# A change to a kernel

A Trainium2 kernel in Tile. Each change is traced through the code before it is run; then its result is given, and at the end why.

## The inputs

From the reference program:

~~~python
D_MODEL = 1024
BATCH = 1
SEQ = 256
DEPTH = 2
N_META = 16
N_MIXERS = 2
N_A_LAYERS = (DEPTH + 1) // 2
N_B_LAYERS = DEPTH // 2
DA_HEADS = 8
DA_HEAD_DIM = D_MODEL // (2 * DA_HEADS)
DA_V_DIM = 2 * DA_HEAD_DIM
Q_BLOCK = 128
SUBLN_EPS = 1e-5
RW_HEAD_DIM = 64
RW_HEADS = D_MODEL // RW_HEAD_DIM
RW_DECAY_LORA = 64
RW_AAA_LORA = 64
RW_GATE_LORA = 160
RW_N_MIX = 6
RW_LNX_EPS = 64e-5
D_FF = 2816
N_EXPERTS = 8
TOP_K = 2
D_FF_EXPERT = 3584
LN_EPS = 1e-5
DEEPNORM_ALPHA = (2.0 * DEPTH) ** 0.25
DEEPNORM_BETA = (8.0 * DEPTH) ** -0.25
kernel_name = 'hybrid_diffattn_rwkv7_moe_encoder'
~~~

The reference program's inputs, by name, type and shape:

~~~text
x: float32 [1, 256, 1024]
meta: float32 [16, 1024]
ln_g: float32 [2, 2, 1024]
ln_b: float32 [2, 2, 1024]
attn_w_in: float32 [1, 1024, 3072]
attn_w_o: float32 [1, 1024, 1024]
attn_lam_q1: float32 [1, 64]
attn_lam_k1: float32 [1, 64]
attn_lam_q2: float32 [1, 64]
attn_lam_k2: float32 [1, 64]
attn_subln_g: float32 [1, 128]
ffn_w_gate: float32 [1, 1024, 2816]
ffn_w_up: float32 [1, 1024, 2816]
ffn_w_down: float32 [1, 2816, 1024]
rw_mu: float32 [1, 2, 6, 1024]
rw_w_rkv: float32 [1, 3, 1024, 1024]
rw_w0: float32 [1, 2, 1024]
rw_w1: float32 [1, 2, 1024, 64]
rw_w2: float32 [1, 2, 64, 1024]
rw_a0: float32 [1, 2, 1024]
rw_a1: float32 [1, 2, 1024, 64]
rw_a2: float32 [1, 2, 64, 1024]
rw_g1: float32 [1, 1024, 160]
rw_g2: float32 [1, 160, 1024]
rw_k_k: float32 [1, 1024]
rw_k_a: float32 [1, 1024]
rw_r_k: float32 [1, 16, 64]
rw_lnx_g: float32 [1, 1024]
rw_lnx_b: float32 [1, 1024]
rw_w_o: float32 [1, 1024, 1024]
moe_w_router: float32 [1, 1024, 8]
moe_b_router: float32 [1, 8]
moe_w_gate: float32 [1, 8, 1024, 3584]
moe_w_up: float32 [1, 8, 1024, 3584]
moe_w_down: float32 [1, 8, 3584, 1024]
~~~

## The kernel

This version passes the check below. Parts that the changes do not touch are left out, as marked.

~~~python
import math
from contextlib import ExitStack
import concourse.bass as bass
import concourse.tile as tile
from concourse import mybir
F32 = mybir.dt.float32
F32R = mybir.dt.float32r
I32 = mybir.dt.int32
AF = mybir.ActivationFunctionType
OP = mybir.AluOpType
AX = mybir.AxisListType
PSUM = bass.MemoryType.PSUM
D = 1024
NF = 8
T = 272
# ... lines 16 to 18 left out
TQ = (0, 96, 176)
LAYOUT, WIDTH = {}, [0, 0, 0]
for _t, _n, _w in ((0, 'ident', 128), (0, 'ones_h', 128), (0, 'ones_d', 128), (0, 'toep', 448),
# ... lines 22 to 25 left out
def const_tables():
# ... lines 27 to 30 left out
    c['ident'] = p == r
    c['ones_d'] = np.full((128, 128), 1.0 / D)
    c['ones_h'] = np.full((128, 128), 1.0 / 128)
# ... lines 34 to 55 left out
class Trunk:
    def __init__(self, tc, I, out, dbg=None):
        self.tc, self.nc, self.I, self.out, self.dbg = tc, tc.nc, I, out, dbg or {}
        self.n_parts, self.n_loads, self.pool_every, self.wraw2 = 0, 0, 0, None
    def row_ap(self, src, offset, ap):
        return bass.AP(tensor=src.tensor, offset=src.offset + offset, ap=ap)
    def col(self, src, offset, n):
        return self.row_ap(src, offset, [[1, 128], [128, n]])
    def load(self, src, r0, kt, c0, nc_, pitch):
        self.n_loads += 1
        pool = self.wraw2 if self.wraw2 and self.n_loads % 9 > 2 else self.wraw
        raw = pool.tile([128, 2048], F32, name="w_raw")[:, :kt * nc_].rearrange("p (k c) -> p k c", k=kt)
        self.nc.sync.dma_start(raw, self.row_ap(src, r0 * pitch + c0, [[pitch, 128], [128 * pitch, kt], [1, nc_]]))
        return raw
    def parts(self, raw):
        nc = self.nc
        kt, n = raw.shape[1], raw.shape[2]
        f = lambda t: t[:, :kt * n].rearrange("p (k c) -> p k c", k=kt)
        hi = f(self.wsp.tile([128, 1024], F32R, name="w_hi"))
        lo = f(self.wsp.tile([128, 1024], F32R, name="w_lo"))
        nc.scalar.copy(hi, raw)
        self.n_parts += 1
        eng = nc.gpsimd if self.pool_every and self.n_parts % self.pool_every == 0 else nc.vector
        eng.tensor_tensor(lo, raw, hi.bitcast(F32), op=OP.subtract)
        return hi, lo
    def mm3(self, ps, wh, wl, xh, xl, start, stop):
        mm = self.nc.tensor.matmul
        mm(ps, wh, xh, start=start, stop=False)
        mm(ps, wh, xl, start=False, stop=False)
        mm(ps, wl, xh, start=False, stop=stop)
    def split(self, hi, lo, src):
        self.nc.scalar.copy(hi, src)
        self.nc.vector.tensor_tensor(lo, src, hi.bitcast(F32), op=OP.subtract)
# ... lines 89 to 92 left out
    def ln_add(self, f, ps, resid):
        nc = self.nc
        y = self.y[:, f, :]
        nc.vector.scalar_tensor_tensor(y, resid, ALPHA, ps, op0=OP.mult, op1=OP.add)
        if f == 0:
            nc.scalar.activation(self.ln_s[:, 1, :], y, AF.Square)
            nc.gpsimd.tensor_copy(self.ln_s[:, 0, :], y)
        else:
            sq = self.ln_sq.tile([128, T], F32, name="ln_q", bufs=2)
            nc.scalar.activation(sq, y, AF.Square)
            eng = nc.gpsimd if f < 6 else nc.vector
            eng.tensor_tensor(self.ln_s[:, 0, :], self.ln_s[:, 0, :], y, op=OP.add)
            eng.tensor_tensor(self.ln_s[:, 1, :], self.ln_s[:, 1, :], sq, op=OP.add)
    def ln_end(self, pool, psum, g, b, xo, hi, lo, tag):
        nc = self.nc
        ps = psum.tile([128, 2, 512], F32, name=tag, bufs=1)
# ... lines 109 to 112 left out
        nc.scalar.copy(st[:, 2, :], ps[:, 0, :T])
        nc.vector.tensor_tensor(st[:, 0, :], ps[:, 1, :T], st[:, 0, :], op=OP.subtract)
        nc.scalar.activation(st[:, 1, :], st[:, 0, :], AF.Ln, bias=self.eps_ln)
        nc.scalar.activation(st[:, 1, :], st[:, 1, :], AF.Exp, scale=-0.5)
        for f in range(NF):
            y, bf = self.y[:, f, :], b[:, f:f + 1]
            eng = nc.gpsimd if f % 2 else nc.vector
            eng.tensor_tensor(y, y, st[:, 2, :], op=OP.subtract)
        for f in range(NF):
            y, bf = self.y[:, f, :], b[:, f:f + 1]
            nc.vector.scalar_tensor_tensor(y, y, g[:, f:f + 1], st[:, 1, :], op0=OP.mult, op1=OP.mult)
            x = xo(f)
            if hi is None:
                nc.scalar.activation(x, y, AF.Identity, bias=bf)
            else:
                h, l = hi[:, f, :], lo[:, f, :]
                nc.scalar.activation(h, y, AF.Identity, bias=bf)
                nc.vector.scalar_tensor_tensor(l, y, bf, h.bitcast(F32), op0=OP.add, op1=OP.subtract)
                nc.gpsimd.tensor_tensor(x, h.bitcast(F32), l.bitcast(F32), op=OP.add)
    def constants(self, cp):
        nc, I = self.nc, self.I
        blobs = [cp.tile([128, w], F32, name=f"blob{t}") for t, w in enumerate(WIDTH[:2])]
        nc.scalar.dma_start(blobs[0], I['consts0'])
        self.late = [(blobs[1], I['consts1'])]
        self.c = {n: blobs[t][:, o:o + w] for n, (t, o, w) in LAYOUT.items() if t < 2}
        self.ident = self.c['ident']
        self.ones_d = self.c['ones_d']
        self.eps_ln = cp.tile([128, 1], F32, name="eps_ln")
        nc.vector.memset(self.eps_ln, LN_EPS)
        self.mhalf = cp.tile([128, 4], F32, name="mhalf")
        nc.vector.memset(self.mhalf, -0.5)
        self.alpha_i = cp.tile([128, 128], F32, name="alpha_i")
        self.pt = pt = cp.tile([128, 2, 128], F32, name="ptile")
        self.hkt = cp.tile([128, 2, 8], F32, name="hk")
        self.mu = pt[:, 0, 0:96].rearrange("p (n i f) -> p n i f", n=2, i=6)
        self.hw0 = pt[:, 0, 96:112]
        self.ha0 = pt[:, 0, 112:128]
        self.k_k, self.k_a, self.r_k = (pt[:, 1, 8 * i:8 * i + 8] for i in range(3))
        self.lng = pt[:, 1, 24:40].rearrange("p (j f) -> p j f", j=2)
        self.lnb = pt[:, 1, 40:56].rearrange("p (j f) -> p j f", j=2)
        self.lxg, self.lxb = pt[:, 1, 56:64], pt[:, 1, 64:72]
        self.g8 = pt[:, 1, 72:73]
        self.hk, self.ohk = self.hkt[:, 0, :], self.hkt[:, 1, :]
    def params(self, tmp, psum, tag):
        nc, I = self.nc, self.I
        rows = tmp.tile([128, 2, 128], F32, name="prow", bufs=1)
        nc.gpsimd.memset(rows[:, 1, :], 0.0)
        r = 0
        for t, n, k in ((1, 'attn_subln_g', 1), (0, 'rw_mu', 96), (0, 'rw_w0', 16), (0, 'rw_a0', 16), (1, 'rw_k_k', 8),
                        (1, 'rw_k_a', 8), (1, 'rw_r_k', 8), (1, 'ln_g', 16), (1, 'ln_b', 16), (1, 'rw_lnx_g', 8),
                        (1, 'rw_lnx_b', 8)):
            if t == 0 and n == 'rw_mu' or n == 'rw_k_k':
                r = 0
            at = 72 if n == 'attn_subln_g' else r
            nc.scalar.dma_start(rows[at:at + k, t, :], self.row_ap(I[n], 0, [[128, k], [1, 128]]))
            r += k
        ps = psum.tile([128, 2, 128], F32, name=tag, bufs=2)
        for t in range(2):
            nc.tensor.transpose(ps[:, t, :], rows[:, t, :], self.ident)
        pt = self.pt
        nc.vector.tensor_copy(pt, ps)
        nc.vector.tensor_scalar(pt[:, 0, 96:128], pt[:, 0, 96:128], 0.5, None, op0=OP.mult)
        nc.vector.tensor_scalar(self.g8, self.g8, 0.8, None, op0=OP.mult)
# ... lines 176 to 182 stand in the diff
        dist = ap_.tile([96, 3, T], F32R, name="dist", bufs=1)
        for t, q0 in enumerate(TQ):
            nc.vector.tensor_copy(dist[:, t, :], self.c['toep'][:96, 176 - q0:176 - q0 + T])
        eyes = ap_.tile([96, H, 96], F32R, name="eyes", bufs=1)
        for h in range(H):
            nc.scalar.activation(eyes[:, h, :], self.ident[:96, :96], AF.Copy, scale=-8.0 * 2.0 ** -(h + 1))
        ones_h = self.c['ones_h']
        eps = ap_.tile([128, 1], F32, name="eps_sub", bufs=1)
        nc.vector.memset(eps, 1e-5)
        g8 = self.g8
        lv = ap_.tile([128, 4, 64], F32, name="lv", bufs=1)
        for i, n in enumerate(('attn_lam_q1', 'attn_lam_k1', 'attn_lam_q2', 'attn_lam_k2')):
            nc.gpsimd.dma_start(lv[:, i, :], self.row_ap(I[n], 0, [[0, 128], [1, 64]]))
        ld = ap_.tile([128, 2], F32, name="ld", bufs=1)
        lp = ap_.tile([128, 2, 64], F32, name="lp", bufs=1)
        for i in range(2):
            nc.vector.scalar_tensor_tensor(lp[:, i, :], lv[:, 2 * i, :], 1.0, lv[:, 2 * i + 1, :],
                                           op0=OP.mult, op1=OP.mult, accum_out=ld[:, i:i + 1])
        nc.scalar.activation(ld, ld, AF.Exp)
# ... lines 202 to 290 stand in the diff
        with ExitStack() as stack:
            lp = stack.enter_context(tc.tile_pool(name="l0", bufs=1))
            xh = lp.tile([128, NF, T], F32R, name="xh")
            xl = lp.tile([128, NF, T], F32R, name="xl")
            oh = lp.tile([128, NF, T], F32R, name="oh")
            ol = lp.tile([128, NF, T], F32R, name="ol")
            self.ln_begin(lp)
            psum = stack.enter_context(tc.tile_pool(name="l0p", bufs=1, space=PSUM))
            acc_i = [0]
            def acc():
                acc_i[0] += 1
                tag, n = (("pj", 3), ("pt", 2), ("pj", 3), ("pt", 2), ("pj", 3))[acc_i[0] % 5]
                return psum.tile([128, 512], F32, name=tag, bufs=n)[:, :T]
            with tc.tile_pool(name="att", bufs=2) as ap_:
                xa = self.y.rearrange("p f t -> p (f t)")[:, :2 * D].rearrange("p (i d) -> p i d", i=2)
                xm = ap_.tile([16, D], F32, name="xm", bufs=1)
                nc.sync.dma_start(xa[:, 0, :], self.row_ap(I['x'], 0, [[D, 128], [1, D]]))
                nc.sync.dma_start(xm, self.row_ap(I['meta'], 0, [[D, 16], [1, D]]))
                nc.sync.dma_start(xa[:, 1, :], self.row_ap(I['x'], 128 * D, [[D, 128], [1, D]]))
                for f in range(NF):
                    ps = psum.tile([128, T], F32, name="pj", bufs=3)
                    fs = slice(f * 128, f * 128 + 128)
                    nc.tensor.transpose(ps[:, 0:16], xm[:, fs], self.ident[:16, :16])
                    for i in range(2):
# ... lines 315 to 335 stand in the diff
                    NH = 22
                    hh = fp.tile([128, NH, T], F32R, name="hh")
                    hl = fp.tile([128, NH, T], F32R, name="hl")
                    for c in range(11):
                        rg = self.load(I['ffn_w_gate'], 0, NF, c * 256, 256, 2816)
                        ru = self.load(I['ffn_w_up'], 0, NF, c * 256, 256, 2816)
                        ws = [(self.parts(rg[:, :, j * 128:j * 128 + 128]), self.parts(ru[:, :, j * 128:j * 128 + 128]))
                              for j in range(2)]
                        pss = [[acc() for _ in range(2)] for _ in range(2)]
                        for js in (((0, 1),) if c == 0 else ((0,), (1,))):
                            for k in range(NF):
                                for j in js:
                                    for i in range(2):
                                        w = ws[j][i]
                                        self.mm3(pss[j][i], w[0][:, k, :], w[1][:, k, :], xh[:, k, :], xl[:, k, :],
                                                 k == 0, k == NF - 1)
                        for j in range(2):
                            s = fp.tile([128, T], F32, name="ff_s", bufs=2)
                            nc.scalar.activation(s, pss[j][0], AF.Silu)
                            nc.vector.tensor_tensor(s, s, pss[j][1], op=OP.mult)
                            self.split(hh[:, 2 * c + j, :], hl[:, 2 * c + j, :], s)
                    nc.scalar.preload_act_table_set('natural_log_exp_and_others')
                    for f2 in range(4):
                        pss = [acc() for _ in range(2)]
                        for k0, kn in ((0, 8), (8, 8), (16, 6)):
                            raw = self.load(I['ffn_w_down'], k0 * 128, kn, f2 * 256, 256, D)
                            for j in range(2):
                                wh, wl = self.parts(raw[:, :, j * 128:j * 128 + 128])
                                for k in range(kn):
                                    kk = k0 + k
                                    self.mm3(pss[j], wh[:, k, :], wl[:, k, :], hh[:, kk, :], hl[:, kk, :],
                                             kk == 0, kk == NH - 1)
                        for j in range(2):
                            self.ln_add(2 * f2 + j, pss[j], xT[:, 2 * f2 + j, 1:T + 1])
                self.ln_end(lp, psum, self.lng[:, 1, :], self.lnb[:, 1, :], lambda f: xT[:, f, 1:T + 1], None, None, "ps_s")
                self.debug('h2', xT)
    def debug(self, name, xT):
        if name in self.dbg:
            for f in range(NF):
                self.nc.sync.dma_start(self.dbg[name][f], xT[:, f, 1:T + 1])
    def mixed(self, mp, i, split, to=None, t0=0):
        nc = self.nc
        res = []
        for f in range(NF):
            t = mp.tile([128, T], F32, name="mix_t", bufs=2)
            nc.vector.scalar_tensor_tensor(t, self.dxp[:, f, :], self.mu[:, 0, i, f:f + 1], self.xT[:, f, 1:T + 1],
                                           op0=OP.mult, op1=OP.add)
            if not split:
                o = to(f) if to else mp.tile([128, T], F32, name="mix_o", bufs=8)
                if f % 2:
                    nc.vector.scalar_tensor_tensor(o, self.dxn[:, f, t0:], self.mu[:, 1, i, f:f + 1], t[:, t0:],
                                                   op0=OP.mult, op1=OP.add)
                    res.append(o)
                    continue
                a = mp.tile([128, T], F32, name="mix_a", bufs=2)
                nc.scalar.activation(a, self.dxn[:, f, :], AF.Copy, scale=self.mu[:, 1, i, f:f + 1])
                nc.gpsimd.tensor_tensor(o, a[:, t0:], t[:, t0:], op=OP.add)
                res.append(o)
                continue
            nc.vector.scalar_tensor_tensor(t, self.dxn[:, f, :], self.mu[:, 1, i, f:f + 1], t, op0=OP.mult, op1=OP.add)
            h = mp.tile([128, T], F32R, name="mix_h", bufs=8)
            l = mp.tile([128, T], F32R, name="mix_l", bufs=8)
            self.split(h, l, t)
            res.append((h, l))
        return res
    def projections(self, lp, mp, psum):
        nc, I = self.nc, self.I
        xT = self.xT
        self.dxp = mp.tile([128, NF, T], F32, name="dxp")
        self.dxn = mp.tile([128, NF, T], F32, name="dxn")
        for f in range(NF):
            nc.vector.tensor_tensor(self.dxp[:, f, :], xT[:, f, 0:T], xT[:, f, 1:T + 1], op=OP.subtract)
            nc.gpsimd.tensor_tensor(self.dxn[:, f, :], xT[:, f, 2:T + 2], xT[:, f, 1:T + 1], op=OP.subtract)
        self.kT = lp.tile([128, NF, T], F32, name="kT")
        self.kk = lp.tile([128, NF, T], F32, name="kk")
        pss = psum.tile([16, T], F32, name="pss", bufs=1)
# ... lines 412 to 414 left out
        for c in range(4):
            raw = self.load(I['rw_w_rkv'], D, NF, c * 256, 256, D)
            for j in range(2):
                f = 2 * c + j
                wh, wl = self.parts(raw[:, :, j * 128:j * 128 + 128])
                ps = psum.tile([128, T], F32, name="pj")
                for k in range(NF):
                    self.mm3(ps, wh[:, k, :], wl[:, k, :], xs[k][0], xs[k][1], k == 0, k == NF - 1)
                nc.scalar.copy(self.kT[:, f, :], ps)
                q = mp.tile([128, T], F32, name="k_sq", bufs=2)
                nc.scalar.activation(q, ps, AF.Square, scale=self.k_k[:, f:f + 1])
                nc.tensor.matmul(pss, self.c['sel'][:, 16 * f:16 * f + 16], q, start=f == 0, stop=f == NF - 1)
# ... lines 427 to 430 left out
        for i, n, dst in ((3, 'rw_w1', self.tw), (4, 'rw_a1', self.ta)):
            xs = self.mixed(mp, i, False)
            w = self.wraw.tile([128, 2048], F32, name="w_raw")[:, :1024].rearrange("p (k d r) -> p k d r", k=NF, d=2)
            for d in range(2):
                nc.sync.dma_start(w[:, :, d, :], self.row_ap(I[n], d * D * 64, [[64, 128], [64 * 128, NF], [1, 64]]))
            ps = psum.tile([128, T], F32, name="pj")
            for k in range(NF):
                nc.tensor.matmul(ps, w[:, k].rearrange("p d r -> p (d r)"), xs[k], start=k == 0, stop=k == NF - 1)
            for d in range(2):
                s = slice(64 * d, 64 * d + 64)
                nc.scalar.activation(dst[s, d, :], ps[s], AF.Tanh if i == 3 else AF.Copy)
# ... lines 442 to 445 left out
        nc.scalar.activation(rn, pss, AF.Sqrt)
        nc.vector.tensor_scalar(rn, rn, 1e-12, None, op0=OP.max)
        nc.vector.reciprocal(rn, rn)
        for f in range(NF):
            ps = psum.tile([128, T], F32, name="pj")
# ... lines 451 to 454 left out
    def rv(self, sp, psum, f, S):
        nc = self.nc
        if f % 2 == 0:
            self.w_rv = [self.load(self.I['rw_w_rkv'], i * D, NF, f * 128, 256, D) for i in (0, 2)]
            self.w2a2 = sp.tile([128, 2, 256], F32, name="w2a2")
            for i, n in enumerate(('rw_w2', 'rw_a2')):
                nc.scalar.dma_start(self.w2a2[:, i, :], self.row_ap(self.I[n], f * 128, [[D, 128], [1, 256]]))
        S['w2'], S['a2'] = (self.w2a2[:, i, f % 2 * 128:f % 2 * 128 + 128] for i in range(2))
        S['r'] = sp.tile([128, T], F32, name="rT")
        S['v'] = sp.tile([128, T], F32, name="vT", bufs=3)
        for i, dst in enumerate((S['r'], S['v'])):
# ... lines 466 to 469 left out
            nc.scalar.copy(dst, ps)
    def gates(self, sp, psum):
        nc, I = self.nc, self.I
# ... lines 473 to 475 left out
        for h, (a, n) in enumerate(((0, 128), (128, 32))):
# ... lines 477 to 479 left out
            nc.scalar.activation(tg[:n, h, :], ps[:n, :256], AF.Tanh, scale=0.5)
            nc.vector.tensor_scalar(tg[:n, h, :], tg[:n, h, :], 0.5, 0.5, op0=OP.mult, op1=OP.add)
        g2 = self.wraw.tile([128, 2048], F32, name="w_raw").rearrange("p (h c) -> p h c", h=2)
        nc.sync.dma_start(g2[:, 0, :], self.row_ap(I['rw_g2'], 0, [[D, 128], [1, D]]))
        nc.sync.dma_start(g2[:32, 1, :], self.row_ap(I['rw_g2'], 128 * D, [[D, 32], [1, D]]))
        for f in range(NF):
            ps = psum.tile([128, T], F32, name="pf", bufs=1)
            fs = slice(f * 128, f * 128 + 128)
            nc.tensor.matmul(ps[:, :256], g2[:, 0, fs], tg[:, 0, :], start=True, stop=False)
            nc.tensor.matmul(ps[:, :256], g2[:32, 1, fs], tg[:32, 1, :], start=False, stop=True)
            nc.scalar.copy(self.gT[:, f, :], ps[:, :256])
    def scan_consts(self, sp):
# ... lines 492 to 497 left out
        self.X = [sp.tile([128, 4, 192], F32, name=f"X{i}", bufs=1) for i in range(6)]
# ... lines 499 to 504 left out
        for t in self.BK + self.X[0:2]:
            nc.vector.memset(t, 0.0)
    def bank(self, psum, tag="pi"):
        return psum.tile([128, 512], F32, name=tag, bufs=2)
    def prep(self, sp, psum, f, S):
        nc = self.nc
        LO, HI = slice(0, 64), slice(64, 128)
        kk, kT, rT, vT = self.kk[:, f, :], self.kT[:, f, :], S['r'], S['v']
# ... lines 513 to 518 left out
        S['X'], S['GA'], S['TK'], kds = [], [], [], []
        QC = S['QC'] = sp.tile([128, 8, 64], F32, name="QC")
        QD = S['QD'] = sp.tile([128, 9, 16], F32, name="QD")
        for d in range(2):
            ps = self.bank(psum, "pa")[:, :T]
            nc.tensor.matmul(ps, S['w2'], self.tw[:, d, :], start=True, stop=True)
            th = sp.tile([128, T], F32, name="th", bufs=1)
            nc.scalar.activation(th, ps, AF.Tanh, bias=self.hw0[:, 8 * d + f:8 * d + f + 1], scale=0.5)
            u = self.u[d]
            aux.tensor_scalar(m4(u, 1, 65), tok(th), 1.0, None, op0=OP.add)
            if d == 0:
                nc.gpsimd.tensor_scalar(u[:, 1:17], th[:, 0:16], 1.0, None, op0=OP.add)
            cs = sp.tile([128, 277], F32, name="cs", bufs=1)
            nc.vector.tensor_tensor_scan(cs, self.c['seg'], u, 0.0, op0=OP.mult, op1=OP.add)
            em = sp.tile([128, 277], F32, name="em", bufs=2)
            ep = sp.tile([128, 277], F32, name="ep", bufs=2)
            nc.scalar.activation(em, cs, AF.Exp, scale=-CD)
            nc.scalar.activation(ep, cs, AF.Exp, scale=CD)
# ... lines 537 to 542 left out
            ps = self.bank(psum, "pa")[:, :T]
            nc.tensor.matmul(ps, S['a2'], self.ta[:, d, :], start=True, stop=True)
            ta = sp.tile([128, T], F32, name="ta_")
            nc.scalar.activation(ta, ps, AF.Tanh, bias=self.ha0[:, 8 * d + f:8 * d + f + 1], scale=0.5)
            kd = sp.tile([128, T], F32, name="kd")
            nc.scalar.activation(kd, ta, AF.Identity, bias=self.ohk[:, f:f + 1], scale=self.hk[:, f:f + 1])
            aux.tensor_tensor(kd, kd, kT, op=OP.mult)
            kds.append(kd)
            nc.vector.scalar_tensor_tensor(ta, ta, 1.0, kk, op0=OP.add, op1=OP.mult)
            BK, X = self.BK[d], self.X[f % 3 * 2 + d]
# ... lines 553 to 557 left out
            aux.tensor_tensor(X[LO, :, 0:64], tok(kk)[LO], p_a[LO], op=OP.mult)
            nc.vector.tensor_tensor(X[:, :, 64:128], tok(rT), p_r, op=OP.mult)
            aux.tensor_tensor(X[HI, :, 128:192], tok(kk)[HI], p_a[HI], op=OP.mult)
# ... lines 561 to 566 left out
            if d == 1:
                pq = self.bank(psum, "pa").rearrange("p (c j) -> p c j", c=8)
                for c in range(4):
                    nc.tensor.matmul(pq[LO, c, :], X[:, c, 0:64], BK[:, c, 0, 0:64], start=True, stop=True)
                    nc.tensor.matmul(pq[HI, c, :], X[:, c, 128:192], BK[:, c, 1, 64:128], start=True, stop=True)
                gm = self.c['gmask'][:, 0:64].unsqueeze(1).to_broadcast([128, 4, 64])
                nc.vector.tensor_tensor(QC[:, 4:8, :], pq[:, 0:4, :], gm, op=OP.mult)
            strict, incl = (self.c['gmask'][:, 192 * d + o:192 * d + o + 64].unsqueeze(1).to_broadcast([128, 4, 64]) for o in (0, 64))
            for h, s, o in ((0, LO, HI), (1, HI, LO)):
                pg = self.bank(psum, "pa").rearrange("p (c a) -> p c a", c=4)
                for c in range(4):
                    nc.tensor.matmul(pg[:, c, :], BK[:, c, h, :], X[:, c, 64 * h:64 * h + 128], start=True, stop=True)
                al, rh = pg[:, :, 64 * h:64 * h + 64], pg[:, :, 64 - 64 * h:128 - 64 * h]
                if d == 0:
                    nc.vector.tensor_tensor(QC[s, 0:4, :], al[s], strict[s], op=OP.mult)
                nc.vector.tensor_tensor(X[o, :, 128 * h:128 * h + 64], al[o], strict[o], op=OP.mult)
                nc.vector.tensor_tensor(GA[:, :, h, :], rh, incl, op=OP.mult)
            for h, s in ((0, LO), (1, HI)):
                pt = self.bank(psum, "pa")[:, :256].rearrange("p (c j) -> p c j", c=4)
                for c in range(4):
                    nc.tensor.transpose(pt[:, c, :], BK[s, c, h, :], self.ident[s, s])
                nc.scalar.copy(TK[:, :, h, :], pt)
            S['X'].append(X)
            S['GA'].append(GA)
            S['TK'].append(TK)
# ... lines 592 to 594 left out
        for h, s in ((0, LO), (1, HI)):
            pg = self.bank(psum, "pa")
            nc.tensor.matmul(pg[:, 0:16], bkm[s, 64 * h:64 * h + 128], xm[s, h, 64 * h:64 * h + 16], start=True, stop=True)
            nc.tensor.transpose(pg[:, 64:128], bkm[s, 64 * h:64 * h + 128], self.ident[s, s])
            nc.vector.tensor_tensor(gsm[:, h, :], pg[:, 0:16], fm, op=OP.mult)
            nc.scalar.copy(tkm[:, h, :], pg[:, 64:128])
# ... lines 601 to 606 left out
        nc.gpsimd.tensor_tensor(b, kds[0][:, NMETA:], kds[1][:, NMETA:], op=OP.add)
        nc.vector.scalar_tensor_tensor(b, b, self.r_k[:, f:f + 1], rT[:, NMETA:], op0=OP.mult, op1=OP.mult)
        ps = self.bank(psum, "pa")
        nc.tensor.matmul(ps[:, :256], self.c['bones'], b, start=True, stop=True)
        S['bv'] = bv = sp.tile([128, 256], F32, name="bv", bufs=3)
        nc.vector.tensor_tensor(bv, ps[:, :256], vT[:, NMETA:], op=OP.mult)
    def values(self, sp, psum, f, S):
        nc = self.nc
        LO, HI = slice(0, 64), slice(64, 128)
        vT, rm = S['v'], self.rm[f % 2]
        R = S['R'] = sp.tile([128, 4, 2, 2, 64], F32, name="R")
        pv = self.bank(psum)[:, :320].rearrange("p (c j) -> p c j", c=5)
        for c in range(5):
            t0, n = (NMETA + 64 * c, 64) if c < 4 else (0, 16)
            nc.tensor.transpose(pv[0:n, c, :], vT[HI, t0:t0 + n], self.ident[HI, HI])
            nc.tensor.matmul(pv[64:64 + n, c, :], vT[LO, t0:t0 + n], self.ident[LO, LO], start=True, stop=True)
        for h, s in ((0, HI), (1, LO)):
            nc.scalar.copy(R[s, :, :, h, :], pv[s, 0:4, :].unsqueeze(2).to_broadcast([64, 4, 2, 64]))
            nc.vector.tensor_copy(rm[s.start:s.start + 16, h, :], pv[s.start:s.start + 16, 4, :])
        nc.gpsimd.memset(R[LO, 3, 1, 0, :], 0.0)
        nc.gpsimd.memset(R[HI, 3, 1, 1, :], 0.0)
    def inverse(self, sp, psum, S):
# ... lines 629 to 634 left out
        nc.vector.tensor_reduce(QD[:, 0:8, :], pr.rearrange("p q b i -> p q i b"), axis=AX.X, op=OP.add)
        H = ((0, slice(0, 64)), (1, slice(64, 128)))
        QL, RT, TF = self.QL, self.RT, S['TF']
        for h, s in H:
# ... lines 639 to 641 left out
        for i in range(15, 0, -1):
# ... lines 643 to 645 left out
            nc.vector.tensor_tensor(TD[:, :, i:16], TD[:, :, i:16], b, op=OP.add)
# ... lines 647 to 655 left out
        ps = self.bank(psum).rearrange("p (q j) -> p q j", q=8)
        for q in range(8):
            for h, s in H:
                nc.tensor.matmul(ps[s, q, :], QL[:, q, h, :], TT[:, q, :], start=True, stop=True)
        for h, s in H:
            nc.scalar.copy(RT[s, :, h, :], ps[s])
        ps = self.bank(psum).rearrange("p (q j) -> p q j", q=8)
        for q in range(8):
            for h, s in H:
                nc.tensor.matmul(ps[s, q, :], RT[:, q, h, :], T16[:, q, :], start=True, stop=True)
        nc.vector.tensor_tensor(T16, T16, ps, op=OP.add)
        TB = sp.tile([128, 512], F32, name="inv_s").rearrange("p (q j) -> p q j", q=8)
        nc.vector.transpose(flat(TB), flat(T16))
        for h, s in H:
            nc.scalar.copy(TF[s, 0:4, h, :], T16[s, 0:4, :])
            nc.scalar.copy(TF[s, 4:8, h, :], TB[s, 4:8, :])
        ps = self.bank(psum)[:, :256].rearrange("p (q j) -> p q j", q=8)
        A, B = slice(0, 32), slice(32, 64)
        for q in range(8):
            for h in range(2):
                a, b = slice(64 * h, 64 * h + 32), slice(64 * h + 32, 64 * h + 64)
                nc.tensor.matmul(ps[b, q, :], QC[a, q, B], TB[a, q, A], start=True, stop=True)
        R2 = sp.tile([128, 8, 32], F32, name="inv_r2", bufs=1)
        for h in range(2):
            b = slice(64 * h + 32, 64 * h + 64)
            nc.scalar.copy(R2[b], ps[b])
        ps = self.bank(psum)[:, :256].rearrange("p (q j) -> p q j", q=8)
        for q in range(8):
            for h in range(2):
                a, b = slice(64 * h, 64 * h + 32), slice(64 * h + 32, 64 * h + 64)
# ... lines 686 to 689 left out
        for h in range(2):
            a, b = slice(64 * h, 64 * h + 32), slice(64 * h + 32, 64 * h + 64)
            nc.vector.tensor_copy(TF[a, 0:4, h, B], ps[a, 0:4, :])
            nc.scalar.copy(TF[b, 4:8, h, A], ps[b, 4:8, :])
    def chain(self, sp, psum, f, S):
        nc = self.nc
        xm, rm, R, tkm = self.xm[f % 3], self.rm[f % 2], S['R'], S['tkm']
        LO, HI = slice(0, 64), slice(64, 128)
# ... lines 698 to 702 left out
        def state(d, c, pc, keep):
            for h, s in heads:
# ... lines 705 to 707 left out
                else:
                    nc.vector.scalar_tensor_tensor(R[s, c, d, h, :], pc[s, 2, :], e, Zk[d][s], op0=OP.mult, op1=OP.add)
# ... lines 710 to 713 left out
        nc.scalar.copy(wm, pc[:, 0, :])
        for s in (LO, HI):
            nc.tensor.matmul(pc[s, 1, :], S['Tm'][s, :], wm[s, :], start=True, stop=True)
        nc.scalar.copy(rm[LO, 0, :], pc[LO, 1, :])
# ... lines 718 to 721 left out
        py = psum.tile([128, 4, 2, 64], F32, name="py", bufs=1)
        for i in range(4):
            cs = (i, 3 - i)
            pcs = [steps(d) for d in range(2)]
            for d in range(2):
                for h, s in heads:
                    nc.tensor.matmul(pcs[d][s, 0, :], S['X'][d][:, cs[d], 128 * h:128 * h + 64], R[:, cs[d], d, h, :],
                                     start=True, stop=True)
            for d in range(2):
                for h, s in heads:
                    nc.tensor.matmul(py[s, cs[d], d, :], S['X'][d][s, cs[d], 64:128], R[s, cs[d], d, h, :], start=d == 0,
                                     stop=False)
            W = sp.tile([128, 2, 64], F32, name="W")
            for d in range(2):
                nc.scalar.copy(W[:, d, :], pcs[d][:, 0, :])
            for d in range(2):
                if i < 3 and (i or not d):
                    Zk[d] = sp.tile([128, 64], F32, name=f"Zk{d}")
                    for h, s in heads:
                        nc.scalar.activation(Zk[d][s], R[s, cs[d], d, h, :], AF.Copy, scale=pend[s, d, cs[d] - d:cs[d] - d + 1])
            for d in range(2):
                for h, s in heads:
                    nc.tensor.matmul(pcs[d][s, 1, :], S['TF'][:, 4 * d + cs[d], h, :], W[:, d, :], start=True, stop=True)
            for d in range(2):
                nc.scalar.copy(R[LO, cs[d], d, 0, :], pcs[d][LO, 1, :])
# ... lines 747 to 758 left out
    def outputs(self, sp, py):
        Y = sp.tile([128, 4, 64], F32, name="Y", bufs=1)
        self.nc.scalar.copy(Y, py[:, :, 0, :])
        self.nc.vector.tensor_tensor(Y, Y, py[:, :, 1, :], op=OP.add)
        return Y
    def norm(self, sp, psum, f, Y, bv):
        nc = self.nc
        LO, HI = slice(0, 64), slice(64, 128)
        st = sp.tile([128, 3, 4], F32, name="gn_s")
        nc.vector.tensor_reduce(st[:, 0, :], Y, axis=AX.X, op=OP.add)
        nc.vector.tensor_scalar(st[:, 0, :], st[:, 0, :], 1.0 / 64, None, op0=OP.mult)
        nc.gpsimd.tensor_tensor(Y, Y, st[:, 0, :].unsqueeze(2).to_broadcast([128, 4, 64]), op=OP.subtract)
        sq = sp.tile([128, 256], F32, name="tmp").rearrange("p (c j) -> p c j", c=4)
        nc.scalar.activation(sq, Y, AF.Square)
        nc.vector.tensor_reduce(st[:, 1, :], sq, axis=AX.X, op=OP.add)
        nc.vector.tensor_scalar(st[:, 1, :], st[:, 1, :], 1.0 / 64, 64e-5, op0=OP.mult, op1=OP.add)
        nc.gpsimd.tensor_tensor(st[:, 2, :], st[:, 1, :], self.mhalf, op=OP.pow)
        nc.vector.tensor_tensor(Y, Y, st[:, 2, :].unsqueeze(2).to_broadcast([128, 4, 64]), op=OP.mult)
        pt = self.bank(psum)
        for c in range(4):
            nc.tensor.transpose(pt[LO, 64 * c:64 * c + 64], Y[LO, c, :], self.ident[LO, LO])
            nc.tensor.matmul(pt[HI, 64 * c:64 * c + 64], Y[HI, c, :], self.ident[HI, HI], start=True, stop=True)
        o = sp.tile([128, 256], F32, name="tmp")
        nc.scalar.activation(o, pt[:, :256], AF.Identity, scale=self.lxg[:, f:f + 1], bias=self.lxb[:, f:f + 1])
        nc.gpsimd.tensor_tensor(o, o, bv, op=OP.add)
# ... lines 784 to 786 left out
    def rwkv(self, psums):
        tc, nc, I = self.tc, self.nc, self.I
        with tc.tile_pool(name="l1", bufs=1) as lp:
            with tc.tile_pool(name="wsp", bufs=4) as self.wsp, tc.tile_pool(name="mix", bufs=1) as mp, tc.tile_pool(name="mixp", bufs=4, space=PSUM) as psum:
                self.projections(lp, mp, psum)
            psum = psums.enter_context(tc.tile_pool(name="scanp", bufs=1, space=PSUM))
            with tc.tile_pool(name="scan", bufs=2) as sp:
                self.scan_consts(sp)
                S = [{} for _ in range(NF)]
                self.rv(sp, psum, 0, S[0])
                self.prep(sp, psum, 0, S[0])
                for t in [self.QL, self.RT, self.TF[0]] + self.X[2:]:
# ... lines 799 to 820 left out
    def out_begin(self, psum):
        nc = self.nc
        tags = (("pa", 2), ("pa", 2), ("pf", 1), ("pi", 2))
        acc = [psum.tile([128, 512], F32, name=n, bufs=b) for n, b in tags]
        self.acc = [acc[0:2], acc[2:4]]
# ... lines 826 to 870 left out
        nc, I = self.nc, self.I
# ... lines 872 to 895 left out
            pl = psum.tile([128, 8], F32, name="py", bufs=1)
# ... lines 897 to 903 left out
        nc.vector.tensor_reduce(m, lg, axis=AX.X, op=OP.max)
# ... lines 905 to 907 left out
        nc.vector.tensor_reduce(m, p, axis=AX.X, op=OP.add)
# ... lines 909 to 921 left out
        nc.vector.tensor_reduce(rank, cmp, axis=AX.X, op=OP.add)
# ... lines 923 to 926 left out
        nc.vector.tensor_reduce(m, p, axis=AX.X, op=OP.add)
        nc.vector.reciprocal(m, m)
        nc.vector.tensor_tensor(self.gate, p, m.unsqueeze(2).to_broadcast([128, 2, 8]), op=OP.mult)
        pp = psum.tile([128, 3, 8], F32, name="py", bufs=1)
        nc.tensor.matmul(pp[:, 0, :], self.c['before'], self.sel[:, 0, :], start=True, stop=True)
        nc.tensor.matmul(pp[:, 1, :], self.c['one'], self.sel[:, 0, :], start=True, stop=False)
        nc.tensor.matmul(pp[:, 1, :], self.c['before'], self.sel[:, 1, :], start=False, stop=True)
# ... lines 934 to 954 left out
        for i, src in enumerate((self.h3h, self.h3l)):
            x = mp.tile([128, NF, 128], F32R, name=f"xe{i}")
            for q in range(2):
                ps = psum.tile([128, 4, 128], F32, name="pt", bufs=2)
# ... lines 959 to 968 left out
        ps = psum.tile([128, 4, 128], F32, name="pt", bufs=2)
# ... lines 970 to 973 left out
    def halves(self, src, r0, kt, c0, n, pitch):
        raw = self.load(src, r0, kt, c0, n, pitch)
        step = 1024 // n
        return [self.parts(raw[:, i:i + step, :]) for i in range(0, kt, step)]
    def gate_up(self, mp, psum, xe, wsrc, between=None):
# ... lines 979 to 994 left out
    def hidden(self, mp, psum, s):
        nc = self.nc
        pt = psum.tile([128, 4, 128], F32, name="pt", bufs=2)
# ... lines 998 to 1019 left out
                ps = psum.tile([128, 512], F32, name="pt", bufs=2)
# ... lines 1021 to 1025 left out
    def finish(self, mp, psum, n, hid, src, pd, lists):
        e, j = divmod(n, 7)
        if j == 0:
            pd[e] = [psum.tile([128, 512], F32, name=f"pd{q}", bufs=2) for q in range(2)]
        self.down(hid, src(e, j), pd[e], j == 0, j == 6)
        if j == 6:
            self.combine(mp, psum, e, pd.pop(e), lists.pop(e)[1])
    def moe(self, ep, psums, scanp):
        tc, nc, I = self.tc, self.nc, self.I
# ... lines 1035 to 1037 left out
        with tc.tile_pool(name="wsp", bufs=5) as self.wsp, tc.tile_pool(name="wraw2", bufs=6) as self.wraw2, \
                tc.tile_pool(name="moe", bufs=2) as mp, ExitStack() as ps:
# ... lines 1040 to 1042 left out
            def src(e, j):
# ... lines 1044 to 1067 left out
            with tc.If(most > 128):
                for e in range(8):
                    xe, os = self.gather(mp, psum, e, 128)
                    acc = mp.tile([128, 2, 512], F32, name="acc", bufs=1)
                    nc.vector.memset(acc, 0.0)
                    with tc.For_i(0, 7, 1) as j:
                        pd = [psum.tile([128, 512], F32, name=f"pd{q}", bufs=2) for q in range(2)]
                        def dyn(kind, half):
                            raw = self.wraw.tile([128, 2048], F32, name="w_raw")
# ... lines 1077 to 1098 left out
    def build(self):
        tc, nc = self.tc, self.nc
        only = self.dbg.get('only')
        with tc.tile_pool(name="consts", bufs=1) as cp, tc.tile_pool(name="wraw", bufs=3) as self.wraw:
            self.constants(cp)
            if 'h2in' in self.I or 'tmoin' in self.I:
                with tc.tile_pool(name="cps", bufs=1, space=PSUM) as psum, tc.tile_pool(name="ctmp", bufs=1) as tmp:
# ... lines 1106 to 1110 left out
            xT = self.xT = self.act.tile([128, NF, T + 2], F32, name="xT")
# ... lines 1112 to 1116 left out
            elif 'tmoin' not in self.I:
                with tc.tile_pool(name="wsp", bufs=6) as self.wsp:
# ... lines 1119 to 1141 left out
def trunk(tc, I, out, dbg=None):
# ... lines 1143 to 1147 left out
def kernel(**inputs):
# ... lines 1149 to 1152 left out
    arrays, I = {}, {}
    given = {n: inputs[n] for n in _INS}
    given.update(const_tables())
    for n, a in given.items():
        a = np.ascontiguousarray(np.asarray(a))
        arrays[f"in_{n}_dram"] = a
        I[n] = nc.dram_tensor(f"in_{n}_dram", a.shape, mybir.dt.from_np(a.dtype), kind="ExternalInput").ap()
# ... lines 1160 to 1164 left out
~~~

## The check

Each version is built for the chip and then run in the instruction-level simulator with its race detector on. The run must end, and the outputs must be finite and agree with the reference within bounds. A version can fail by a data race, a semaphore race, a deadlock, NaN or inf, wrong values, a read of memory that it has not written, or a refusal by the build. The simulator fills memory that was never written with NaN and refuses most reads of bytes that still belong to an earlier tile. Tile gives a tile its slot at its first write; tiles of one tag take their slots in the order in which the code first writes them, while other ready work may be reordered; a deadlock over slots is found when the kernel is built.

## Change 1, to the kernel above

~~~diff
--- before.py
+++ after.py
@@ -176,7 +176,7 @@
         nc.vector.tensor_scalar(self.hkt[:, 0, :], self.k_a, 0.5, None, op0=OP.mult)
         nc.vector.tensor_scalar(self.alpha_i, self.ident, ALPHA, None, op0=OP.mult)
         nc.vector.tensor_scalar(self.hkt[:, 1, :], self.k_a, -0.5, 1.0, op0=OP.mult, op1=OP.add)
-    def attention(self, ap_, psum, xT, xh, xl, oh, ol):
+    def attention(self, ap_, psum, xT, xh, xl, oh, ol, fill):
         tc, nc, I = self.tc, self.nc, self.I
         w_in, H = I['attn_w_in'], 8
         nc.scalar.preload_act_table_set('natural_log_exp_and_others')
@@ -202,89 +202,117 @@
         nlam = ap_.tile([128, 1], F32, name="nlam", bufs=1)
         nc.vector.tensor_scalar(nlam, ld[:, 1:2], ld[:, 0:1], -0.2, op0=OP.subtract, op1=OP.add)
         raws, W = {}, {}
-        def weights(h):
+        def weights(h, i):
             if h % 2 == 0:
-                for i in range(3):
-                    raws[i] = self.load(w_in, 0, NF, i * D + h * 128, 256, 3 * D)
+                raws[i] = self.load(w_in, 0, NF, i * D + h * 128, 256, 3 * D)
             c0 = (h % 2) * 128
-            W[h] = [self.parts(raws[i][:, :, c0:c0 + 128]) for i in range(3)]
-        weights(0)
-        for h in range(H):
-            pq = []
-            for i in range(3):
-                ps = psum.tile([128, T], F32, name="pj", bufs=3)
-                wh, wl = W[h][i]
-                for k in range(NF):
-                    self.mm3(ps, wh[:, k, :], wl[:, k, :], xh[:, k, :], xl[:, k, :], k == 0, k == NF - 1)
-                pq.append(ps)
-            if h == 0:
-                self.params(ap_, psum, "pt")
-                for dst, src in self.late:
-                    nc.scalar.dma_start(dst, src)
-            if h + 1 < H:
-                weights(h + 1)
-            ps = pq[0]
-            A = ap_.tile([128, 2, T], F32R, name="att_q")
-            for c in range(2):
-                s, o = slice(64 * c, 64 * c + 64), slice(64 - 64 * c, 128 - 64 * c)
-                nc.scalar.copy(A[s, c, :], ps[s])
-                nc.vector.tensor_tensor(A[o, c, :], ps[s], A[s, c, :].bitcast(F32), op=OP.subtract)
-            ps = pq[1]
-            KH = ap_.tile([128, 2, T], F32R, name="att_kh")
-            KL = ap_.tile([128, T], F32R, name="att_kl")
-            for c in range(2):
-                s, o = slice(64 * c, 64 * c + 64), slice(64 - 64 * c, 128 - 64 * c)
-                nc.scalar.copy(KH[s, c, :], ps[s])
-                nc.scalar.copy(KH[o, c, :], ps[s])
-                nc.vector.tensor_tensor(KL[s, :], ps[s], KH[s, c, :].bitcast(F32), op=OP.subtract)
-            vT = ap_.tile([128, T], F32, name="att_v")
-            nc.scalar.copy(vT, pq[2])
+            W[h, i] = self.parts(raws[i][:, :, c0:c0 + 128])
+        H0 = {h: {} for h in range(H)}
+        def project(h, i):
+            ps = psum.tile([128, T], F32, name="pj", bufs=3)
+            wh, wl = W.pop((h, i))
+            for k in range(NF):
+                self.mm3(ps, wh[:, k, :], wl[:, k, :], xh[:, k, :], xl[:, k, :], k == 0, k == NF - 1)
+            s_, o_ = ((slice(64 * c, 64 * c + 64) for c in range(2)), (slice(64 - 64 * c, 128 - 64 * c) for c in range(2)))
+            if i == 0:
+                A = H0[h]['A'] = ap_.tile([128, 2, T], F32R, name="att_q")
+                for c, (s, o) in enumerate(zip(s_, o_)):
+                    nc.scalar.copy(A[s, c, :], ps[s])
+                    nc.vector.tensor_tensor(A[o, c, :], ps[s], A[s, c, :].bitcast(F32), op=OP.subtract)
+            elif i == 1:
+                KH = H0[h]['KH'] = ap_.tile([128, 2, T], F32R, name="att_kh")
+                KL = H0[h]['KL'] = ap_.tile([128, T], F32R, name="att_kl")
+                for c, (s, o) in enumerate(zip(s_, o_)):
+                    nc.scalar.copy(KH[s, c, :], ps[s])
+                    nc.scalar.copy(KH[o, c, :], ps[s])
+                    nc.vector.tensor_tensor(KL[s, :], ps[s], KH[s, c, :].bitcast(F32), op=OP.subtract)
+            else:
+                vT = H0[h]['vT'] = ap_.tile([128, T], F32, name="att_v")
+                nc.scalar.copy(vT, ps)
+        def values(h):
             pv = psum.tile([96, 3, 128], F32, name="pt", bufs=2)
             for t, k0 in enumerate(TQ):
-                nc.tensor.transpose(pv[:, t, :], vT[:, k0:k0 + 96], self.ident)
-            vh = ap_.tile([96, 3, 128], F32R, name="att_vh")
-            vl = ap_.tile([96, 3, 128], F32R, name="att_vl")
+                nc.tensor.transpose(pv[:, t, :], H0[h]['vT'][:, k0:k0 + 96], self.ident)
+            vh = H0[h]['vh'] = ap_.tile([96, 3, 128], F32R, name="att_vh")
+            vl = H0[h]['vl'] = ap_.tile([96, 3, 128], F32R, name="att_vl")
             self.split(vh, vl, pv)
             nc.gpsimd.memset(vh[0:16, 2, :].bitcast(F32), 0.0)
             nc.gpsimd.memset(vl[0:16, 2, :].bitcast(F32), 0.0)
-            aTh = ap_.tile([96, 3, T], F32R, name="att_ah")
-            aTl = ap_.tile([96, 3, T], F32R, name="att_al")
-            for t, q0 in enumerate(TQ):
-                sc = psum.tile([96, 2, 512], F32, name="ps_s", bufs=1)
-                for c in range(2):
-                    q = A[:, c, q0:q0 + 96]
-                    nc.tensor.matmul(sc[:, c, :T], q, KH[:, c, :], start=True, stop=False)
-                    nc.tensor.matmul(sc[:, c, :T], A[64 * c:64 * c + 64, c, q0:q0 + 96], KL[64 * c:64 * c + 64, :], start=False,
-                                     stop=False)
-                    nc.tensor.matmul(sc[:, c, :T], eyes[:, h, :], dist[:, t, :], start=False, stop=True)
-                m = ap_.tile([96, 6], F32, name="att_m", bufs=3)
-                nc.vector.tensor_reduce(m[:, 0:2], sc[:, :, :T], axis=AX.X, op=OP.max)
-                nc.vector.tensor_scalar(m[:, 0:2], m[:, 0:2], -0.125, None, op0=OP.mult)
-                p = ap_.tile([96, 2, T], F32, name="att_p", bufs=3)
-                for c in range(2):
-                    nc.scalar.activation(p[:, c, :], sc[:, c, :T], AF.Exp, bias=m[:, c:c + 1], scale=0.125,
-                                         accum_out=m[:, 2 + c:3 + c])
-                nc.vector.reciprocal(m[:, 4:6], m[:, 2:4])
-                nc.vector.tensor_scalar(p[:, 1, :], p[:, 1, :], m[:, 5:6], nlam[:96], op0=OP.mult, op1=OP.mult)
-                nc.vector.scalar_tensor_tensor(p[:, 0, :], p[:, 0, :], m[:, 4:5], p[:, 1, :],
-                                               op0=OP.mult, op1=OP.add)
-                pa = psum.tile([96, 3, 128], F32, name="pt", bufs=2)
-                for j, k0 in enumerate(TQ):
-                    nc.tensor.transpose(pa[:, j, :96], p[:, 0, k0:k0 + 96], self.ident[:96, :96])
-                self.split(aTh[:, :, q0:q0 + 96], aTl[:, :, q0:q0 + 96], pa[:, :, :96])
-            po = psum.tile([128, T], F32, name="po", bufs=1)
+            H0[h]['aT'] = [ap_.tile([96, 3, T], F32R, name="att_" + n) for n in ("ah", "al")]
+            H0[h]['p'] = {}
+        def scores(h, t):
+            q0 = TQ[t]
+            A, KH, KL = (H0[h][n] for n in ('A', 'KH', 'KL'))
+            sc = psum.tile([96, 2, 512], F32, name="ps_s", bufs=1)
+            for c in range(2):
+                nc.tensor.matmul(sc[:, c, :T], A[:, c, q0:q0 + 96], KH[:, c, :], start=True, stop=False)
+                nc.tensor.matmul(sc[:, c, :T], A[64 * c:64 * c + 64, c, q0:q0 + 96], KL[64 * c:64 * c + 64, :], start=False,
+                                 stop=False)
+                nc.tensor.matmul(sc[:, c, :T], eyes[:, h, :], dist[:, t, :], start=False, stop=True)
+            m = ap_.tile([96, 6], F32, name="att_m", bufs=3)
+            nc.vector.tensor_reduce(m[:, 0:2], sc[:, :, :T], axis=AX.X, op=OP.max)
+            nc.vector.tensor_scalar(m[:, 0:2], m[:, 0:2], -0.125, None, op0=OP.mult)
+            p = H0[h, t] = ap_.tile([96, 2, T], F32, name="att_p", bufs=3)
+            for c in range(2):
+                nc.scalar.activation(p[:, c, :], sc[:, c, :T], AF.Exp, bias=m[:, c:c + 1], scale=0.125,
+                                     accum_out=m[:, 2 + c:3 + c])
+            nc.vector.reciprocal(m[:, 4:6], m[:, 2:4])
+            nc.vector.tensor_scalar(p[:, 1, :], p[:, 1, :], m[:, 5:6], nlam[:96], op0=OP.mult, op1=OP.mult)
+            nc.vector.scalar_tensor_tensor(p[:, 0, :], p[:, 0, :], m[:, 4:5], p[:, 1, :], op0=OP.mult, op1=OP.add)
+        def turn(h, t):
+            q0 = TQ[t]
+            p = H0.pop((h, t))
+            pa = psum.tile([96, 3, 128], F32, name="pt", bufs=2)
+            for j, k0 in enumerate(TQ):
+                nc.tensor.transpose(pa[:, j, :96], p[:, 0, k0:k0 + 96], self.ident[:96, :96])
+            aTh, aTl = H0[h]['aT']
+            self.split(aTh[:, :, q0:q0 + 96], aTl[:, :, q0:q0 + 96], pa[:, :, :96])
+        def weigh(h):
+            po = H0[h]['po'] = psum.tile([128, T], F32, name="po", bufs=1)
+            (aTh, aTl), vh, vl = (H0[h][n] for n in ('aT', 'vh', 'vl'))
             for j in range(3):
                 self.mm3(po, vh[:, j, :], vl[:, j, :], aTh[:, j, :], aTl[:, j, :], j == 0, j == 2)
-            sq = ap_.tile([128, T], F32, name="att_sq")
+            sq = H0[h]['sq'] = ap_.tile([128, T], F32, name="att_sq")
             nc.scalar.activation(sq, po, AF.Square)
+        def finish(h):
             pm = psum.tile([128, T], F32, name="pt", bufs=2)
-            nc.tensor.matmul(pm, ones_h, sq, start=True, stop=True)
+            nc.tensor.matmul(pm, ones_h, H0[h]['sq'], start=True, stop=True)
             rs = ap_.tile([128, T], F32, name="att_rs")
             nc.scalar.activation(rs, pm, AF.Ln, bias=eps)
             nc.scalar.activation(rs, rs, AF.Exp, scale=-0.5)
             o = ap_.tile([128, T], F32, name="att_o")
-            nc.vector.scalar_tensor_tensor(o, po, g8, rs, op0=OP.mult, op1=OP.mult)
+            nc.vector.scalar_tensor_tensor(o, H0[h]['po'], g8, rs, op0=OP.mult, op1=OP.mult)
             self.split(oh[:, h, :], ol[:, h, :], o)
+            H0[h] = None
+        for i in range(3):
+            weights(0, i)
+        for i in range(3):
+            project(0, i)
+            weights(1, i)
+        self.params(ap_, psum, "pt")
+        for dst, src in self.late:
+            nc.scalar.dma_start(dst, src)
+        for h in range(H):
+            nxt = h + 1 < H
+            for i in range(3):
+                scores(h, i)
+                if i == 0:
+                    if h:
+                        weigh(h - 1)
+                    values(h)
+                else:
+                    turn(h, i - 1)
+                if nxt:
+                    project(h + 1, i)
+                    if h + 2 < H:
+                        weights(h + 2, i)
+                else:
+                    fill(i)
+                if i == 0 and h:
+                    finish(h - 1)
+            turn(h, 2)
+        weigh(H - 1)
+        finish(H - 1)
     def layer0(self):
         tc, nc, I = self.tc, self.nc, self.I
         xT = self.xT
@@ -315,21 +343,29 @@
                         nc.tensor.transpose(ps[:, 16 + 128 * i:144 + 128 * i], xa[:, i, fs], self.ident)
                     self.split(xh[:, f, :], xl[:, f, :], ps)
                     nc.gpsimd.tensor_tensor(xT[:, f, 1:T + 1], xh[:, f, :].bitcast(F32), xl[:, f, :].bitcast(F32), op=OP.add)
-                self.attention(ap_, psum, xT, xh, xl, oh, ol)
+                ws, pss = {}, {}
+                def out_weights(f):
+                    if f % 2 == 0:
+                        ws['raw'] = self.load(I['attn_w_o'], 0, NF, f * 128, 256, D)
+                    ws[f] = self.parts(ws['raw'][:, :, f % 2 * 128:f % 2 * 128 + 128])
+                def out_sum(f, ks):
+                    for k in ks:
+                        self.mm3(pss[f], ws[f][0][:, k, :], ws[f][1][:, k, :], oh[:, k, :], ol[:, k, :],
+                                 k == 0, k == NF - 1)
+                def fill(f):
+                    out_weights(f)
+                    pss[f] = psum.tile([128, T], F32, name="pj", bufs=3)
+                    out_sum(f, range(NF - 1 - (f == 0)))
+                self.attention(ap_, psum, xT, xh, xl, oh, ol, fill)
+                for f in range(3):
+                    out_sum(f, range(NF - 1 - (f == 0), NF))
+                    self.ln_add(f, pss[f], xT[:, f, 1:T + 1])
+                for f in range(3, NF):
+                    out_weights(f)
+                    pss[f] = acc()
+                    out_sum(f, range(NF))
+                    self.ln_add(f, pss[f], xT[:, f, 1:T + 1])
             if True:
-                for fg in ((0, 1, 2), (3, 4, 5), (6, 7)):
-                    ws = {}
-                    for f in fg:
-                        if f % 2 == 0:
-                            raw = self.load(I['attn_w_o'], 0, NF, f * 128, 256, D)
-                        ws[f] = self.parts(raw[:, :, f % 2 * 128:f % 2 * 128 + 128])
-                    pss = {f: acc() for f in fg}
-                    for k in range(NF):
-                        for f in fg:
-                            self.mm3(pss[f], ws[f][0][:, k, :], ws[f][1][:, k, :], oh[:, k, :], ol[:, k, :],
-                                     k == 0, k == NF - 1)
-                    for f in fg:
-                        self.ln_add(f, pss[f], xT[:, f, 1:T + 1])
                 self.ln_end(lp, psum, self.lng[:, 0, :], self.lnb[:, 0, :], lambda f: xT[:, f, 1:T + 1], xh, xl, "ps_s")
                 self.debug('h1', xT)
                 with tc.tile_pool(name="ffn", bufs=1) as fp:
~~~

### Trace

**Step 1: the hunks in order.**
- `attention` gains a parameter `fill`.
- `weights(h)` becomes `weights(h, i)`. It touches `w_raw` (3 slots), `w_hi`/`w_lo` (6 slots each) and the keys of `W`.
- The head body is cut into `project`, `values`, `scores`, `turn`, `weigh` and `finish`. They touch PSUM tags `pj` 3, `pt` 2, `ps_s` 1, `po` 1, the `att_*` SBUF tags, and the dict `H0`.
- `params` and the late constant load still stand after all three projections of head 0, now also after `weights(1, i)`.
- A new driver loop overlaps head h's scores with projections of h+1, weights of h+2 and the tail of h-1.
- In `layer0`, the output projection for f = 0..2 begins inside attention through `fill`. Its remaining terms and f = 3..7 run inside the `att` pool, one f at a time. The old grouped loop goes, and so do its eight `acc()` calls.

**Step 2: raw weights.** Is `raws[i]` replaced before its odd head has used it? The prologue loads `raws[0..2]` with `weights(0, i)`, then `weights(1, i)` reads columns 128:256 of each. At h=0, `weights(2, 0)` loads a fresh `w_raw`; the previous owner was last read by `weights(1, 0)`, written earlier. At h=1, `weights(3, i)` takes no load and reads the `raws[i]` of head 2. At h=5, `weights(7, i)` is the last, using loads made at h=4. Three live raws meet three slots, and every replaced one has all its readers earlier in the text.

**Step 3: split weights.** The prologue's `weights(0, i)` calls make 3 pairs. Each `project` pops one before the next `weights` makes one, so 3 pairs are pending against 6 slots. During h=6 `project(7, 0..2)` pops the last keys and `h + 2 < H` is false, so `W` is empty. At h=7 `fill(0..2)` makes three pairs that live past attention: 3 of 6. Afterwards `out_weights(3)` to `(7)` each make one, used up by the next `out_sum`. There is no slot cycle.

**Step 4: operand tiles with 2 slots.** `project(1, 0)` writes `att_q` while head 0 still has scores t=1,2 to do. A(0) and A(1) fit two slots. A(2) is first written at h=1 after `scores(1, 0)`; its slot belonged to A(0), last read in `scores(0, 2)`. `att_kh` and `att_kl` follow the same count at i=1. `att_v` of head 1 is written at the end of h=0, and `values(0)` read head 0's copy at i=0. `att_vh`/`att_vl`: `weigh(h - 1)` stands before `values(h)`, so at most two are live. `att_ah`/`att_al` are first written by `turn(h, 0)`, after `weigh(h - 1)`. `att_sq` of h-1 is read by `finish(h - 1)` in the same trip.

**Step 5: scores and dictionary.** `scores(h, t)` stores p under `(h, t)` and `turn(h, t)` pops it: at i=1 `turn(h, 0)`, at i=2 `turn(h, 1)`, then `turn(h, 2)`. At most two p tiles are live for three slots. `H0[h]['aT']` is made by `values(h)` at i=0, ahead of `turn(h, 0)` at i=1. `H0[h] = None` comes in `finish(h)`, and nothing later indexes h. The generators `s_` and `o_` are consumed once by one `zip`; i=2 leaves them alone. The column ranges written by `turn` are 0:96, 96:192 and 176:272, covering all 272 before `weigh`; the overlap rewrites the same queries.

**Step 6: PSUM banks.** 3 `pj` + 2 `pt` + 2 for `ps_s` + 1 `po` = 8, the eight banks. `po` of h-1 is written in trip h by `weigh(h - 1)` and last read in that trip by `finish(h - 1)`, before trip h+1 writes `po` again. `pt` order in a trip is `values`, `pm`, then three `pa`; each is drained by copies whose targets have free slots. `project` drains its `pj` on the spot. Could a lone slot close a cycle? `ps_s` is drained by the reduce and the Exp calls into `att_p`, whose slot was released by an earlier `turn`. It does not.

**Step 7: the partial output sums.** Is an unfinished head read? At h=7, i=0, `fill(0)` runs before `finish(6)`; its range is `NF - 1 - 1` = 6, so k=0..5, and `finish(5)` ran in trip 6. `fill(1)` and `fill(2)` run after `finish(6)` and use k=0..6. The rest: f=0 takes `range(6, 8)`, f=1,2 take `range(7, 8)`, after `finish(7)`. Each f gets k=0..7 once, with start at k=0 and stop at k=7.

**Step 8: open groups.** Three groups stay open while scores, transposes and `weigh` use start flags. The Trainium skill (PSUM page) says a `first_mm` clears bits over its own 2 KiB bank in the written quadrants only. The open sums each hold a whole `pj` bank, and trip 7 calls no `project`, so no other start reaches those banks. The three `pj` slots are all held, yet nothing before the closing `out_sum` asks for a fourth.

**Step 9: the acc rotation.** The counter is now 5 after layer norm 1 input, rather than 8. Calls 1..5 give `pt`, `pj`, `pt`, `pj`, `pj` for f=3..7. `pj` comes free after `ln_add` of f=0..2. In the FFN, c=0 takes calls 6..9: `pt`, `pj`, `pt`, `pj`. c=1 gives `pj`, `pt`, `pj`, `pt`; c=2 gives `pj`, `pj`, `pt`, `pj`. Any four in the five-cycle hold at most 3 `pj` and 2 `pt`, and first writes follow allocation order. The shifted phase fits.

**Step 10: weight reuse in `layer0`.** `fill(0)` loads columns 0:256, `fill(1)` takes the upper half, `fill(2)` loads 256:512, and `out_weights(3)` uses that same `ws['raw']`. No load comes between. f=4 and f=6 load anew.

**Step 11: the alias on `self.y`.** `xa` is a view of `self.y`, which `ln_add` overwrites. Its only printed readers are the input transposes before attention, and the view is of the same tile, so dependencies are tracked. `ln_add` is first called after attention, with f=0 initialising `ln_s` before f=1 adds to it. `ln_q` is now used while `att` is open; `ln_begin` and its pool are left out, though it receives `lp`, opened outside both phases. No `att` tag grows.

**Step 12: params.** `g8` is scaled in `params`, which stands before the driver loop; its first reader is `finish(0)` at h=1. `alpha_i` and the layer norm vectors are later still. `prow` and one `pt` tile are used while no other `pt` is live. Scores need only `toep` and `ident`, of the first blob.

**Step 13: operands.** The copies, subtracts, matmuls and memsets keep their engines and partition slices. GpSimd gets no PSUM operand: its memsets are to `vh` and `vl`, in SBUF. `po` is the single PSUM input of the final scale. All values come from engines that the old body used.

**Step 14: weighing.** No fault was found. The riskiest new access is `fill(0)` reading `oh` before head 6 is finished; `out_sum(f, range(NF - 1 - (f == 0)))` closes it by stopping at k=5. The remaining doubt is the space used by `ln_q` beside `att`, since `ln_begin`, which picks its pool, is left out. The forecast is a pass.

Verdict before the run: it passes the check (chance of passing: 90 in 100).

### Result

The version passed the check.

## Why change 1 passed

A near version read memory that it had not written, or went out of bounds:

~~~text
RuntimeError: Attempt to read data for sbuf tensor oh_85 (id: 16) accessed memory that's uninitialized
~~~

From that version to this one:

~~~diff
--- before.py
+++ after.py
@@ -356,8 +356,8 @@
                     out_weights(f)
                     pss[f] = psum.tile([128, T], F32, name="pj", bufs=3)
-                    out_sum(f, range(NF - 1))
+                    out_sum(f, range(NF - 1 - (f == 0)))
                 self.attention(ap_, psum, xT, xh, xl, oh, ol, fill)
                 for f in range(3):
-                    out_sum(f, (NF - 1,))
+                    out_sum(f, range(NF - 1 - (f == 0), NF))
                     self.ln_add(f, pss[f], xT[:, f, 1:T + 1])
                 for f in range(3, NF):
~~~

The place most likely to break is the early output projection. In trip 7 at i=0 the order is `scores`, `weigh(h - 1)`, `values(h)`, `fill(0)`, and only then `finish(h - 1)`. So when `fill(0)` runs, `oh` and `ol` hold heads 0 to 5; `finish(6)` has yet to write `oh[:, 6, :]`. Here `out_sum(f, range(NF - 1 - (f == 0)))` gives `range(6)` for f=0, so k stops at 5. `fill(1)` and `fill(2)` follow `finish(6)` and may take k=0..6. After `finish(7)`, `range(NF - 1 - (f == 0), NF)` adds k=6,7 for f=0 and k=7 for f=1,2. Each sum gets k=0..7 once, with one start and one stop.

The near version had `out_sum(f, range(NF - 1))`, so `fill(0)` issued the k=6 matmuls before any write of head 6. Its message names `oh_85` as uninitialized; it prints neither the head nor the term, but the differing lines move only the k=6 term of f=0 out of `fill(0)`, and with that the version passed, so that is the read. The deciding rule comes from the code's order and the stated check: Tile orders a read after writes that come earlier in the text, and a write that comes later cannot supply it. The open sums are safe because each `pj` tile has its own bank, and per the Trainium skill (PSUM page) `first_mm` clears only its own bank.

On a chip. No chip run of this version is shown, and a pass in the simulator leaves that open.

The trace in hindsight. Step 7 decided it: it set `fill(0)` before `finish(6)`, counted k=0..5, and step 14 named the same access as the riskiest. That is the line the near version lacks.

Step 12 is false in "Scores need only `toep` and `ident`": `scores` also reads `nlam[:96]`, built from the `lv` loads. It is written ahead of the driver loop, so the outcome stands.

Step 11 rested on left-out lines of `ln_begin`, which picks the pool of `ln_q`. The pass settles that the build finds space for `ln_q` beside `att`, and that neither the shifted `acc` phase of step 9 nor the three held `pj` slots of step 8 make a deadlock.

To carry over. When an accumulation is started early inside a software-pipelined loop, list for each early piece which producers stand before it in that very trip. Bound its k range piece by piece, since the first piece may stand ahead of a producer that the later ones follow.
